# A change to a kernel

A Trainium2 kernel in Tile for eight cores. Each change is traced through the code before it is run; then its result is given, and at the end why.

## The inputs

From the reference program:

~~~python
D_MODEL = 2048
BATCH = 1
SEQ = 256
DEPTH = 1
CHUNK = 64
PLE_DIM = 256
EPS = 1e-6
GLA_HEADS = 4
GLA_DK = D_MODEL // (2 * GLA_HEADS)
GLA_DV = D_MODEL // GLA_HEADS
GLA_LOWRANK = 16
GLA_TAU = 16.0
DN_HEADS = 16
DN_DK = D_MODEL // DN_HEADS
DN_DV = D_MODEL // DN_HEADS
DN_CONV = 4
D_FF = 4 * D_MODEL
GLA_QK = GLA_HEADS * GLA_DK
GLA_V = GLA_HEADS * GLA_DV
DN_QK = DN_HEADS * DN_DK
DN_V = DN_HEADS * DN_DV
DN_QKV = 2 * DN_QK + DN_V
IN_SPLITS = (GLA_QK, GLA_QK, GLA_V, GLA_V, GLA_LOWRANK, DN_QKV, DN_V, DN_HEADS, DN_HEADS, D_MODEL, D_MODEL)
D_IN = 2 * GLA_QK + 2 * GLA_V + GLA_LOWRANK + DN_QKV + DN_V + 2 * DN_HEADS + 2 * D_MODEL
kernel_name = "hybrid_gla_gated_deltanet_block"
_first_inputs = setup_float32
~~~

The reference program's inputs, by name, type and shape, before any split over the cores:

~~~text
x: bfloat16 [1, 256, 2048]
p: bfloat16 [1, 1, 256, 256]
g_mix: bfloat16 [1, 2048]
w_in: bfloat16 [1, 2048, 18480]
gla_w2: bfloat16 [1, 16, 1024]
gla_b: bfloat16 [1, 1024]
gla_norm: bfloat16 [1, 512]
dn_conv: bfloat16 [1, 4, 6144]
dn_a_log: bfloat16 [1, 16]
dn_dt_bias: bfloat16 [1, 16]
dn_norm: bfloat16 [1, 128]
w_out: bfloat16 [1, 2048, 2048]
g_mlp: bfloat16 [1, 2048]
w_up: bfloat16 [1, 2048, 8192]
w_down: bfloat16 [1, 8192, 2048]
g_ple: bfloat16 [1, 2048]
w_ple_gate: bfloat16 [1, 2048, 2048]
w_ple_proj: bfloat16 [1, 256, 2048]
g_final: bfloat16 [2048]
~~~

## The kernel

This version passes the check below.

~~~python
import numpy as np
import concourse.bass as bass
from concourse import mybir
A = mybir.AluOpType
AF = mybir.ActivationFunctionType
F32 = mybir.dt.float32
F16 = mybir.dt.float16
BF = mybir.dt.bfloat16
AX = ("core_a", "core_b", "hbm")
PAIR = ("core_a", "core_b")
GROUPS = [list(range(8))]
EPS = 1e-6
LIM = 40.0
C_GQ, C_GK, C_GV, C_GG, C_LR = 0, 1024, 2048, 4096, 6144
C_DQ, C_DZ, C_DA, C_DB, C_GA, C_GB = 6160, 12304, 14352, 14368, 14384, 16432
def input_shard_spec():
    return {
        "w_out": (None, None, AX),
        "w_up": (None, None, AX),
        "w_down": (None, AX, None),
        "w_ple_gate": (None, None, AX),
        "w_ple_proj": (None, None, AX),
        "g_mlp": (None, AX),
        "g_ple": (None, AX),
        "g_final": (AX,),
        "dn_a_log": (None, AX),
        "dn_dt_bias": (None, AX),
        "gla_w2": (None, None, PAIR),
        "gla_b": (None, PAIR),
    }
def _const_table():
    j = np.arange(128)[:, None]
    i = np.arange(128)[None, :]
    one = np.ones((128, 128), np.float32)
    parts = [
        (i >= j).astype(np.float32), one,
        ((i // 16 == j // 16) & (i > j)).astype(np.float32),
        ((i // 32 == j // 32) & (i // 16 != j // 16)).astype(np.float32),
        ((i // 64 == j // 64) & (i // 32 != j // 32)).astype(np.float32),
        (i // 64 != j // 64).astype(np.float32),
    ]
    return np.concatenate(parts, axis=1).astype(np.float16)
def kernel(tc, ins, outs):
    nc = tc.nc
    with tc.sbuf_pool(name="keep", bufs=1) as keep, tc.sbuf_pool(name="work", bufs=2) as work, \
            tc.sbuf_pool(name="wts", bufs=8) as wts, tc.sbuf_pool(name="bigs", bufs=2) as bigs, \
            tc.psum_pool(name="pacc", bufs=3) as pacc, tc.psum_pool(name="psm", bufs=2) as psm, \
            tc.psum_pool(name="psd", bufs=3) as psd:
        _body(tc, nc, ins, outs, keep, work, wts, bigs, pacc, psm, psd)
def _body(tc, nc, ins, outs, keep, work, wts, bigs, pacc, psm, psd):
    V, S, G, T = nc.vector, nc.scalar, nc.gpsimd, nc.tensor
    def kt(shape, dt, name):
        return keep.tile(shape, dt, name=name)
    def wt(shape, dt, tag, bufs=None):
        return work.tile(shape, dt, name=tag, tag=tag, bufs=bufs)
    def wslot(shape):
        return wts.tile(shape, BF, name="w", tag="w")
    def big(shape, dt):
        return bigs.tile(shape, dt, name="big", tag="big")
    def m2(shape, dt):
        return keep.tile(shape, dt, name="m2", tag="m2", bufs=6)
    def pa(shape=(128, 2, 256), dt=F32):
        return pacc.tile(list(shape), dt, name="acc", tag="acc")
    def ps(shape, dt=F32):
        return psm.tile(list(shape), dt, name="sm", tag="sm")
    def pd(shape, dt=F32):
        return psd.tile(list(shape), dt, name="dn", tag="dn")
    S.preload_act_table_set("natural_log_exp_and_others")
    gall = [kt([8, 128], F32, f"gall{b}") for b in range(2)]
    landa = [kt([128, 8, 256], BF, f"landa{b}") for b in range(2)]
    landb = [kt([128, 8, 256], BF, f"landb{b}") for b in range(2)]
    mall = [t[:].bitcast(F16) for t in landa]
    yr = fall = landa
    a2 = a3 = landb
    s2 = [kt([8, 128], F32, f"s2{b}") for b in range(2)]
    s3 = [kt([8, 128], F32, f"s3{b}") for b in range(2)]
    fsa = [kt([128, 8, 1], F32, f"fsa{b}") for b in range(2)]
    outs_all = [t[:] for l in (gall, landa, landb, s2, s3, fsa) for t in l]
    ctx = tc.collective(replica_groups=GROUPS, shared_outs=outs_all, sems=12)
    cc = ctx.__enter__()
    sem_i = iter(cc.sems)
    def send(*items, **kw):
        sem = next(sem_i)
        tot = 0
        for dst, src, pat, kind in items:
            tot += cc.remote_dma_broadcast_einops(dst[:], src, remote_sem=sem, **{kind: pat})
        return lambda: cc.wait_inc(sem, tot, acquire=[i[0][:] for i in items])
    x = ins["x"][0]
    xs = big([128, 2, 2048], BF)
    for b in range(2):
        nc.sync.dma_start(out=xs[:, b, :], in_=x[b * 128:(b + 1) * 128, :])
    grow = kt([16, 128], BF, "grow")
    S.dma_start(out=grow[:], in_=ins["g_mix"][0].rearrange("(k p) -> k p", p=128))
    pid = nc.sync.partition_id()
    vpid = nc.vector.partition_id()
    id32 = kt([128, 128], F32, "id32")
    G.memset(id32[:], 0.0)
    G.affine_select(out=id32[:], in_=id32[:], compare_op=A.not_equal, fill=1.0, base=0, pattern=[[-1, 128]], channel_multiplier=1)
    id16 = kt([128, 128], F16, "id16")
    V.tensor_copy(id16[:], id32[:])
    idb = kt([128, 128], BF, "idb")
    V.tensor_copy(idb[:], id32[:])
    w_in = ins["w_in"][0]
    wtile = {}
    def wrows(ap):
        return ap.rearrange("(k p) c -> p k c", p=128)
    def load_w(name, base, hd=False):
        t = wslot([128, 16, 256])
        off = (pid // 2) * 256 + base if hd else pid * 256 + base
        nc.sync.dma_start(out=t[:], in_=wrows(w_in[:, bass.ds(off, 256)]))
        wtile[name] = t
    def small(shape, name, src, dt=BF, dst=None):
        t = kt(shape, dt, name)
        nc.sync.dma_start(out=t[:], in_=src)
        return t
    load_w("dk", C_DQ + 2048)
    wsm = kt([128, 16, 48], BF, "wsm")
    nc.sync.dma_start(out=wsm[:, :, 0:16], in_=wrows(w_in[:, C_LR:C_LR + 16]))
    nc.sync.dma_start(out=wsm[:, :, 16:48], in_=wrows(w_in[:, C_DA:C_DA + 32]))
    glabr = small([2, 128], "glabr", ins["gla_b"][0].rearrange("(k p) -> k p", p=128))
    w2 = small([16, 256], "w2", ins["gla_w2"][0])
    dtb = small([128, 2], "dtb", ins["dn_dt_bias"][0:1, :].to_broadcast([128, 2]))
    alog = small([128, 2], "alog", ins["dn_a_log"][0:1, :].to_broadcast([128, 2]))
    crow = [kt([4, 256], BF, f"crow{part}") for part in range(3)]
    def load_conv(part):
        nc.sync.dma_start(out=crow[part][:], in_=ins["dn_conv"][0][:, bass.ds(pid * 256 + part * 2048, 256)])
    load_conv(1)
    load_w("dq", C_DQ)
    ctab = nc.inline_tensor(_const_table())
    c16 = small([128, 768], "c16", ctab[:, :], F16)
    load_conv(0)
    load_conv(2)
    load_w("dv", C_DQ + 4096)
    load_w("gk", C_GK, True)
    seltab = nc.inline_tensor(np.array([[1.0 if r // 2 == c // 2 else 0.0 for r in range(8)] for c in range(8)], np.float32), name="seltab")
    selc = small([8, 1], "selc", seltab[bass.ds(pid, 1), :].rearrange("a b -> b a"), F32)
    load_w("gq", C_GQ, True)
    load_w("gv", C_GV)
    vrow = kt([7, 128], BF, "vrow")
    nc.sync.dma_start(out=vrow[4:6, :],
                      in_=ins["gla_norm"][0:1, bass.ds((pid % 2) * 256, 256)].rearrange("a (k p) -> (a k) p", p=128))
    nc.sync.dma_start(out=vrow[6:7, :], in_=ins["dn_norm"][0:1, :])
    nc.sync.dma_start(out=vrow[0:2, :], in_=ins["g_mlp"][0].rearrange("(k p) -> k p", p=128))
    nc.sync.dma_start(out=vrow[2:4, :], in_=ins["g_ple"][0].rearrange("(k p) -> k p", p=128))
    load_w("z", C_DZ)
    nrm = kt([128, 640], BF, "nrm")
    nc.sync.dma_start(out=nrm[:, 0:512], in_=ins["gla_norm"][0:1, :].to_broadcast([128, 512]))
    nc.sync.dma_start(out=nrm[:, 512:640], in_=ins["dn_norm"][0:1, :].to_broadcast([128, 128]))
    load_w("gb", C_GB)
    xo = small([128, 2, 256], "xo", x[:, bass.ds(pid * 256, 256)].rearrange("(b p) c -> p b c", p=128))
    load_w("gg", C_GG)
    pp = small([128, 2, 256], "pp", ins["p"][0, 0].rearrange("(b p) c -> p b c", p=128))
    wpj = small([128, 2, 256], "wpj", wrows(ins["w_ple_proj"][0]))
    load_w("ga", C_GA)
    gfb = small([128, 256], "gfb", ins["g_final"][:].rearrange("(a c) -> a c", a=1).to_broadcast([128, 256]))
    wo = wslot([128, 16, 256])
    nc.sync.dma_start(out=wo[:], in_=wrows(ins["w_out"][0]))
    wu = [wslot([128, 16, 256]) for _ in range(4)]
    for q in range(4):
        nc.sync.dma_start(out=wu[q][:], in_=wrows(ins["w_up"][0][:, q * 256:(q + 1) * 256]))
    wd = [wslot([128, 8, 512]) for _ in range(4)]
    for q in range(4):
        nc.sync.dma_start(out=wd[q][:], in_=wrows(ins["w_down"][0][:, q * 512:(q + 1) * 512]))
    wg = wslot([128, 16, 256])
    nc.sync.dma_start(out=wg[:], in_=wrows(ins["w_ple_gate"][0]))
    onesb = kt([128, 128], BF, "onesb")
    V.memset(onesb[:], 1.0)
    ones32 = kt([8, 128], F32, "ones32")
    V.memset(ones32[:], 1.0)
    epsc = kt([128, 4], F32, "epsc")
    V.memset(epsc[:, 0:1], EPS)
    V.memset(epsc[:, 1:2], 1.0)
    V.memset(epsc[:, 2:3], -0.5 * float(np.log(128.0)))
    V.memset(epsc[:, 3:4], -0.5)
    eps_ap = epsc[:, 0:1]
    one_ap = epsc[:, 1:2]
    pgm = ps([128, 16], BF)
    T.transpose(pgm[:], grow[:], idb[0:16, 0:16])
    gmix = kt([128, 16], F32, "gmix")
    V.tensor_copy(gmix[:], pgm[:])
    hT = big([128, 16, 256], F16)
    junk = [wt([128, 1024], BF, "ke") for i in range(2)]
    ss0 = kt([128, 2, 2], F32, "ss0")
    r0 = kt([128, 2], F32, "r0")
    dg = kt([128, 2, 128], F16, "dg")
    for b in range(2):
        S.activation(junk[0][:], xs[:, b, 0:1024], AF.Square, scale=2048.0 ** -0.5, accum_out=ss0[:, b, 0:1])
        V.scalar_tensor_tensor(junk[1][:], xs[:, b, 1024:2048], 1.0 / 2048, xs[:, b, 1024:2048], A.mult, A.mult, accum_out=ss0[:, b, 1:2])
        V.tensor_scalar(r0[:, b:b + 1], ss0[:, b, 0:1], ss0[:, b, 1:2], EPS, A.add, A.add)
        G.tensor_tensor(r0[:, b:b + 1], r0[:, b:b + 1], epsc[:, 3:4], A.pow)
        V.tensor_scalar(dg[:, b, :], id16[:], r0[:, b:b + 1], None, A.mult)
        for q in range(4):
            pt = (ps, pd, pa, pd)[q]((128, 4, 128))
            for k in range(4):
                c = (q * 4 + k) * 128
                T.matmul(pt[:, k, :], xs[:, b, c:c + 128], dg[:, b, :], start=True, stop=True)
            hs = slice(b * 128, b * 128 + 128)
            if q % 2 == 0:
                V.tensor_tensor(hT[:, q * 4:q * 4 + 4, hs], pt[:], gmix[:, q * 4:q * 4 + 4].unsqueeze(2).to_broadcast([128, 4, 128]), A.mult)
            else:
                for k in range(4):
                    S.activation(hT[:, q * 4 + k, hs], pt[:, k, :], AF.Copy, scale=gmix[:, q * 4 + k:q * 4 + k + 1])
    U32 = kt([128, 256], F32, "U32")
    V.tensor_copy(U32[:], c16[:, 0:256])
    INCL = c16[:, 0:256]
    BD16 = c16[:, 256:384]
    OFFM = [c16[:, 384 + 128 * l:512 + 128 * l] for l in range(3)]
    def projT(name):
        w = wtile[name]
        acc = pa()
        for t in range(2):
            for k in range(16):
                T.matmul(acc[:, t, :], w[:, k, t * 128:(t + 1) * 128], hT[:, k, :], start=(k == 0), stop=(k == 15))
        return acc
    def proj_rows(name):
        w = wtile[name]
        acc = pa()
        for b in range(2):
            for k in range(16):
                T.matmul(acc[:, b, :], hT[:, k, b * 128:(b + 1) * 128], w[:, k, :], start=(k == 0), stop=(k == 15))
        return acc
    psml = ps([128, 2, 48])
    for b in range(2):
        for k in range(16):
            T.matmul(psml[:, b, :], hT[:, k, b * 128:(b + 1) * 128], wsm[:, k, :], start=(k == 0), stop=(k == 15))
    sm = kt([128, 2, 20], F32, "smp")
    V.tensor_copy(sm[:, :, 0:16], psml[:, :, 0:16])
    V.tensor_copy(sm[:, :, 16:18], psml[:, :, bass.ds(vpid * 2 + 16, 2)])
    V.tensor_copy(sm[:, :, 18:20], psml[:, :, bass.ds(vpid * 2 + 32, 2)])
    av = kt([128, 2, 2], F32, "av")
    V.tensor_tensor(av[:], sm[:, :, 16:18], dtb[:].unsqueeze(1).to_broadcast([128, 2, 2]), A.add)
    sp = kt([128, 2, 2], F32, "sp")
    S.activation(sp[:], av[:], AF.Abs)
    S.activation(sp[:], sp[:], AF.Exp, scale=-1.0)
    S.activation(sp[:], sp[:], AF.Ln, bias=one_ap)
    V.scalar_tensor_tensor(sp[:], av[:], 0.0, sp[:], A.max, A.add)
    ea = kt([128, 2], F32, "ea")
    S.activation(ea[:], alog[:], AF.Exp)
    gt = kt([128, 2, 2], F32, "gt")
    V.scalar_tensor_tensor(gt[:], sp[:], -1.0, ea[:].unsqueeze(1).to_broadcast([128, 2, 2]), A.mult, A.mult)
    be = kt([128, 2, 2], F32, "be")
    V.tensor_scalar(be[:], sm[:, :, 18:20], -LIM, None, A.max)
    S.activation(be[:], be[:], AF.Exp, scale=-1.0)
    S.activation(be[:], be[:], AF.Ln, bias=one_ap)
    S.activation(be[:], be[:], AF.Exp, scale=-1.0)
    pgc = ps([128, 2, 2])
    T.matmul(pgc[:, 0, :], U32[:, 0:128], gt[:, 0, :], start=True, stop=True)
    T.matmul(pgc[:, 1, :], U32[:, 128:256], gt[:, 0, :], start=True, stop=False)
    T.matmul(pgc[:, 1, :], U32[:, 0:128], gt[:, 1, :], start=False, stop=True)
    gcol = kt([128, 2, 2], F32, "gcol")
    V.tensor_copy(gcol[:], pgc[:])
    E16 = []
    for hd in range(2):
        pgb = ps([128, 256])
        T.matmul(pgb[:, 0:128], gt[:, 0, hd:hd + 1].to_broadcast([128, 128]), U32[:, 0:128], start=True, stop=True)
        T.matmul(pgb[:, 128:256], gt[:, 0, hd:hd + 1].to_broadcast([128, 128]), U32[:, 128:256], start=True, stop=False)
        T.matmul(pgb[:, 128:256], gt[:, 1, hd:hd + 1].to_broadcast([128, 128]), U32[:, 0:128], start=False, stop=True)
        row = []
        for b in range(2):
            W = 256 - 128 * b
            d = wt([128, 256], F32, "dd")
            V.tensor_scalar(d[:, 0:W], pgb[:, 128 * b:256], gcol[:, b, hd:hd + 1], 0.0, A.subtract, A.min)
            e = kt([128, W], F16, f"E{hd}{b}")
            S.activation(d[:, 0:W], d[:, 0:W], AF.Exp)
            G.tensor_tensor(e[:], d[:, 0:W], INCL[:, 0:W], A.mult)
            row.append(e)
        E16.append(row)
    pgb_ = ps([128, 2], BF)
    T.transpose(pgb_[:], glabr[:], idb[0:2, 0:2])
    glab = kt([128, 2], F32, "glab")
    V.tensor_copy(glab[:], pgb_[:])
    lrT = kt([16, 256], F16, "lrT")
    plr = ps([16, 256])
    for b in range(2):
        T.transpose(plr[:, b * 128:(b + 1) * 128], sm[:, b, 0:16], id32[:])
    V.tensor_copy(lrT[:], plr[:])
    pf = ps([128, 2, 256])
    for t in range(2):
        T.matmul(pf[:, t, :], w2[:, t * 128:(t + 1) * 128], lrT[:], start=True, stop=True)
    lg = wt([128, 2, 256], F32, "lg", 1)
    mn = wt([128, 2, 256], F32, "mn", 1)
    cum = m2([128, 2, 256], F32)
    for t in range(2):
        S.activation(lg[:, t, :], pf[:, t, :], AF.Abs, bias=glab[:, t:t + 1])
        V.tensor_scalar(mn[:, t, :], pf[:, t, :], glab[:, t:t + 1], 0.0, A.add, A.min)
    S.activation(lg[:], lg[:], AF.Exp, scale=-1.0)
    S.activation(lg[:], lg[:], AF.Ln, bias=one_ap)
    for t in range(2):
        V.tensor_tensor_scan(cum[:, t, :], mn[:, t, :], lg[:, t, :], 0.0, A.add, A.subtract)
    cw = kt([128, 2, 12], F32, "cw")
    def conv_part(name, part, scale):
        pcv = ps([128, 2, 4], BF)
        for t in range(2):
            T.transpose(pcv[:, t, :], crow[part][:, t * 128:(t + 1) * 128], idb[0:4, 0:4])
        V.tensor_scalar(cw[:, :, part * 4:part * 4 + 4], pcv[:], scale, None, A.mult)
        acc = projT(name)
        zc = wt([128, 2, 260], F32, "zc", 2)
        V.memset(zc[:, :, 0:3], 0.0)
        S.copy(zc[:, :, 3:259], acc[:])
        c = wt([128, 2, 256], F32, "cv")
        for t in range(2):
            S.activation(c[:, t, :], acc[:, t, :], AF.Copy, scale=cw[:, t, part * 4 + 3:part * 4 + 4])
            for tap in range(3):
                V.scalar_tensor_tensor(c[:, t, :], zc[:, t, tap:tap + 256], cw[:, t, part * 4 + tap:part * 4 + tap + 1],
                                       c[:, t, :], A.mult, A.add)
        return c
    c = conv_part("dk", 1, 1.0)
    kf = kt([128, 2, 256], F16, "kf")
    e = wt([128, 2, 256], F32, "ce", 1)
    V.tensor_scalar(e[:], c[:], -LIM, None, A.max)
    S.activation(e[:], e[:], AF.Exp, scale=-1.0)
    S.activation(e[:], e[:], AF.Ln, bias=one_ap)
    S.activation(e[:], e[:], AF.Exp, scale=-1.0)
    V.tensor_tensor(kf[:], c[:], e[:], A.mult)
    ksq = wt([128, 2, 256], BF, "csq", 1)
    S.activation(ksq[:], kf[:], AF.Square)
    pks = pd([128, 2, 2])
    for b in range(2):
        for hd in range(2):
            T.matmul(pks[:, b, hd:hd + 1], ksq[:, hd, b * 128:(b + 1) * 128], onesb[:, 0:1], start=True, stop=True)
    rk = kt([128, 2, 2], F32, "rk")
    S.activation(rk[:], pks[:], AF.Ln, bias=eps_ap)
    last_ln = S.activation(rk[:], rk[:], AF.Exp, scale=-0.5)
    nrk = kt([128, 2, 2], F32, "nrk")
    V.tensor_scalar(nrk[:], rk[:], -1.0, None, A.mult)
    wk = kt([128, 2, 2], F16, "wk")
    V.tensor_tensor(wk[:], rk[:], be[:], A.mult)
    pbw = pd([128, 2, 256])
    for hd in range(2):
        for b in range(2):
            T.matmul(pbw[:, hd, b * 128:(b + 1) * 128], wk[:, b, hd:hd + 1].to_broadcast([128, 128]), id16[:], start=True, stop=True)
    kb = kt([128, 2, 256], F16, "kb")
    V.tensor_tensor(kb[:], kf[:], pbw[:], A.mult)
    NT = [kt([128, 2, 256 - 128 * b], F16, f"NT{b}") for b in range(2)]
    for b in range(2):
        W = 256 - 128 * b
        pk = pd([128, 2, W])
        for hd in range(2):
            T.matmul(pk[:, hd, :], kf[:, hd, b * 128:(b + 1) * 128], kb[:, hd, b * 128:256], start=True, stop=True)
            V.scalar_tensor_tensor(NT[b][:, hd, :], pk[:, hd, :], nrk[:, b, hd:hd + 1], E16[hd][b][:], A.mult, A.mult)
    def pair_mm(l0, r0_, l1, r1_):
        p = pd([128, 2, 2, 128])
        for hd in range(2):
            T.matmul(p[:, hd, 0, :], l0(hd), r0_(hd), start=True, stop=True)
            T.matmul(p[:, hd, 1, :], l1(hd), r1_(hd), start=True, stop=True)
        return p
    I4 = id16[:].unsqueeze(1).unsqueeze(1).to_broadcast([128, 2, 2, 128])
    XT = []
    st = []
    for b in range(2):
        P = wt([128, 2, 2, 128], F16, f"P{b}")
        V.tensor_tensor(P[:, :, 1, :], NT[b][:, :, 0:128], BD16.unsqueeze(1).to_broadcast([128, 2, 128]), A.mult)
        pt = pd([128, 2, 128], F16)
        for hd in range(2):
            T.transpose(pt[:, hd, :], P[:, hd, 1, :], id16[:])
        S.copy(P[:, :, 0, :], pt[:])
        offs = []
        for l in range(3):
            o = kt([128, 2, 128], F16, f"off{b}{l}")
            G.tensor_tensor(o[:], NT[b][:, :, 0:128], OFFM[l].unsqueeze(1).to_broadcast([128, 2, 128]), A.mult)
            offs.append(o)
        X = wt([128, 2, 2, 128], F16, f"X{b}")
        V.tensor_tensor(X[:], P[:], I4, A.add)
        st.append([P, X, offs])
    for it in range(4):
        for b in range(2):
            P, X, offs = st[b]
            if it > 0:
                px = pair_mm(lambda h: X[:, h, 1, :], lambda h: P[:, h, 0, :], lambda h: P[:, h, 0, :], lambda h: X[:, h, 1, :])
                X2 = wt([128, 2, 2, 128], F16, f"X{b}")
                V.tensor_tensor(X2[:], px[:], X[:], A.add)
                st[b][1] = X2
            if it < 3:
                pp2 = pair_mm(lambda h: P[:, h, 1, :], lambda h: P[:, h, 0, :], lambda h: P[:, h, 0, :], lambda h: P[:, h, 1, :])
                P2 = wt([128, 2, 2, 128], F16, f"P{b}")
                S.copy(P2[:], pp2[:])
                st[b][0] = P2
    for l in range(3):
        for b in range(2):
            X, offs = st[b][1], st[b][2]
            py = pd([128, 2, 128])
            for hd in range(2):
                T.matmul(py[:, hd, :], offs[l][:, hd, :], X[:, hd, 0, :], start=True, stop=True)
            Y = wt([128, 2, 128], F16, f"Y{b}")
            S.copy(Y[:], py[:])
            if l < 2:
                px = pair_mm(lambda h: X[:, h, 1, :], lambda h: Y[:, h, :], lambda h: Y[:, h, :], lambda h: X[:, h, 1, :])
                X2 = wt([128, 2, 2, 128], F16, f"X{b}")
                V.tensor_tensor(X2[:], px[:], X[:], A.add)
                st[b][1] = X2
            else:
                px = pd([128, 2, 128])
                for hd in range(2):
                    T.matmul(px[:, hd, :], Y[:, hd, :], X[:, hd, 1, :], start=True, stop=True)
                XI = kt([128, 2, 128], F16, f"XI{b}")
                V.tensor_tensor(XI[:], px[:], X[:, :, 1, :], A.add)
                XT.append(XI)
    def conv_silu(name, part, out):
        c = conv_part(name, part, 0.5)
        e = wt([128, 2, 256], F32, "ce", 1)
        th = S.activation(e[:], c[:], AF.Tanh)
        tc.add_manual_dep(th.ins, last_ln.ins.name, mybir.DependencyInfo(mybir.DependencyClass.NoSync, mybir.DependencyReason.DATA), reason="act tables")
        V.scalar_tensor_tensor(out[:], e[:], 1.0, c[:], A.add, A.mult)
    qf = kt([128, 2, 256], F16, "qf")
    conv_silu("dq", 0, qf)
    qsq = kt([128, 2, 256], BF, "qsq")
    S.activation(qsq[:], qf[:], AF.Square, scale=(128 * EPS) ** 0.5)
    vf = kt([128, 2, 256], F16, "vf")
    conv_silu("dv", 2, vf)
    vr = kt([128, 2, 2, 128], F16, "vr")
    pvr = ps([128, 2, 2, 128], F16)
    for hd in range(2):
        for b in range(2):
            T.transpose(pvr[:, hd, b, :], vf[:, hd, b * 128:(b + 1) * 128], id16[:])
            S.activation(vr[:, hd, b, :], pvr[:, hd, b, :], AF.Copy, scale=be[:, b, hd:hd + 1])
    PT = [kt([128, 2, 256 - 128 * b], F16, f"PT{b}") for b in range(2)]
    for b in range(2):
        W = 256 - 128 * b
        pq = ps([128, 2, W])
        for hd in range(2):
            T.matmul(pq[:, hd, :], kf[:, hd, b * 128:(b + 1) * 128], qf[:, hd, b * 128:256], start=True, stop=True)
            V.scalar_tensor_tensor(PT[b][:, hd, :], pq[:, hd, :], rk[:, b, hd:hd + 1], E16[hd][b][:], A.mult, A.mult)
    refn = kt([128, 2, 4, 2], F32, "refn")
    V.memset(refn[:], 0.0)
    mid = cum[:].rearrange("p t (n c) -> p t n c", c=64)
    V.tensor_scalar(refn[:, :, :, 0], mid[:, :, :, 31], -1.0 / 16, None, A.mult)
    V.tensor_scalar(refn[:, :, :, 1], mid[:, :, :, 31], 1.0 / 16, None, A.mult)
    qe = wt([128, 2, 256], F32, "mn", 1)
    for t in range(2):
        for n in range(4):
            S.activation(qe[:, t, n * 64:(n + 1) * 64], cum[:, t, n * 64:(n + 1) * 64], AF.Exp, bias=refn[:, t, n, 0:1], scale=1.0 / 16)
    aq = projT("gq")
    qin = kt([128, 2, 256], BF, "qin")
    V.scalar_tensor_tensor(qin[:], aq[:], 1.0 / 16, qe[:], A.mult, A.mult)
    ak = projT("gk")
    gks = m2([128, 2, 256], F32)
    S.copy(gks[:], ak[:])
    kin = [kt([128, 2, 64 * (n + 1)], BF, f"kin{n}") for n in range(4)]
    for n in range(4):
        W = 64 * (n + 1)
        ke = wt([128, 2, 256], F32, "ke")
        for t in range(2):
            S.activation(ke[:, t, 0:W], cum[:, t, 0:W], AF.Exp, bias=refn[:, t, n, 1:2], scale=-1.0 / 16)
        V.tensor_tensor(kin[n][:], ke[:, :, 0:W], gks[:, :, 0:W], A.mult)
    av_ = proj_rows("gv")
    gv = kt([128, 2, 256], F16, "gv")
    S.copy(gv[:], av_[:])
    AT = kt([128, 2, 256], F16, "AT")
    psc = ps([128, 2, 256])
    V.memset(AT[:], 0.0)
    for n in range(4):
        for b in range(n // 2 + 1):
            r = min(128, 64 * (n + 1) - 128 * b)
            for t in range(2):
                T.matmul(psc[0:r, b, n * 64:(n + 1) * 64], kin[n][:, t, b * 128:b * 128 + r], qin[:, t, n * 64:(n + 1) * 64],
                         start=(t == 0), stop=(t == 1))
            if b < n // 2:
                V.tensor_copy(AT[:, b, n * 64:(n + 1) * 64], psc[:, b, n * 64:(n + 1) * 64])
            else:
                m = U32[0:r, (n % 2) * 64:(n % 2) * 64 + 64]
                V.tensor_tensor(AT[0:r, b, n * 64:(n + 1) * 64], psc[0:r, b, n * 64:(n + 1) * 64], m, A.mult)
    og = m2([128, 2, 256], F32)
    gwait = []
    for h in range(2):
        hs = slice(h * 128, h * 128 + 128)
        pog = ps([128, 2, 128])
        for t in range(2):
            for b in range(h + 1):
                T.matmul(pog[:, t, :], gv[:, b, t * 128:(t + 1) * 128], AT[:, b, hs], start=(b == 0), stop=(b == h))
        gsq = wt([128, 2, 128], BF, "csqh")
        S.activation(gsq[:], pog[:], AF.Square)
        V.tensor_copy(og[:, :, hs], pog[:])
        pgs = ps([1, 128])
        for t in range(2):
            T.matmul(pgs[:], onesb[:, 0:1], gsq[:, t, :], start=(t == 0), stop=(t == 1))
        gss = kt([1, 128], F32, f"gss{h}")
        V.tensor_copy(gss[:], pgs[:])
        w_ = send((gall[h], gss[:], "R p f -> S (R p) f", "repeat"))
        w_()
    pv = ps([128, 7], BF)
    T.transpose(pv[:], vrow[:], idb[0:7, 0:7])
    vcol = kt([128, 7], F32, "vcol")
    V.tensor_copy(vcol[:], pv[:])
    gmlp, gple, glan, dnn = vcol[:, 0:2], vcol[:, 2:4], vcol[:, 4:6], vcol[:, 6:7]
    gmx = kt([128, 2], F32, "gmx")
    V.tensor_reduce(gmx[:, 0:1], nrm[:], axis=mybir.AxisListType.X, op=A.max, apply_absolute_value=True)
    V.tensor_scalar(gmx[:, 0:1], gmx[:, 0:1], 1e-30, None, A.max)
    V.reciprocal(gmx[:, 1:2], gmx[:, 0:1])
    nn = kt([128, 3], F32, "nn")
    V.tensor_scalar(nn[:, 0:2], glan, gmx[:, 1:2], 0.25, A.mult, A.mult)
    V.tensor_scalar(nn[:, 2:3], dnn, gmx[:, 1:2], 0.25, A.mult, A.mult)
    vn = [kt([128, 2, 128], F16, f"vn{b}") for b in range(2)]
    p1 = pd([128, 2, 128])
    for hd in range(2):
        T.matmul(p1[:, hd, :], XT[0][:, hd, :], vr[:, hd, 0, :], start=True, stop=True)
    V.tensor_copy(vn[0][:], p1[:])
    p2 = pd([128, 2, 128])
    for hd in range(2):
        T.matmul(p2[:, hd, :], NT[0][:, hd, 128:256], vn[0][:, hd, :], start=True, stop=True)
    rhs2 = kt([128, 2, 128], F16, "rhs2")
    V.tensor_tensor(rhs2[:], p2[:], vr[:, :, 1, :], A.add)
    p3 = pd([128, 2, 128])
    for hd in range(2):
        T.matmul(p3[:, hd, :], XT[1][:, hd, :], rhs2[:, hd, :], start=True, stop=True)
    V.tensor_copy(vn[1][:], p3[:])
    od = m2([128, 2, 256], F32)
    for h in range(2):
        hs = slice(h * 128, h * 128 + 128)
        pod = pd([128, 2, 128])
        for hd in range(2):
            T.matmul(pod[:, hd, :], vn[0][:, hd, :], PT[0][:, hd, hs], start=True, stop=(h == 0))
            if h:
                T.matmul(pod[:, hd, :], vn[1][:, hd, :], PT[1][:, hd, :], start=False, stop=True)
        osq = wt([128, 2, 128], BF, "csqh")
        S.activation(osq[:], pod[:], AF.Square, scale=128.0 ** -0.5)
        S.copy(od[:, :, hs], pod[:])
        pn = pd([128, 2])
        for hd in range(2):
            T.matmul(pn[:, hd:hd + 1], osq[:, hd, :], onesb[:, 0:1], start=True, stop=False)
            T.matmul(pn[:, hd:hd + 1], qsq[:, hd, hs], onesb[:, 0:1], start=False, stop=True)
        rd = kt([128, 2], F32, f"rd{h}")
        V.tensor_scalar(rd[:], pn[:], 128.0 * EPS * EPS, None, A.add)
        G.tensor_tensor(rd[:], rd[:], epsc[:, 3:4].to_broadcast([128, 2]), A.pow)
        prd = pd([128, 2, 128])
        for hd in range(2):
            T.matmul(prd[:, hd, :], rd[:, hd:hd + 1].to_broadcast([128, 128]), id32[:], start=True, stop=True)
        V.scalar_tensor_tensor(od[:, :, hs], od[:, :, hs], nn[:, 2:3], prd[:], A.mult, A.mult)
    for h in range(2):
        hs = slice(h * 128, h * 128 + 128)
        pgn = ps([128, 1])
        T.matmul(pgn[:], gall[h][:], selc[:], start=True, stop=True)
        rg = kt([128, 1], F32, f"rg{h}")
        V.tensor_scalar(rg[:], pgn[:], 1.0 / 512, EPS, A.mult, A.add)
        G.tensor_tensor(rg[:], rg[:], epsc[:, 3:4], A.pow)
        prg = ps([128, 128])
        T.matmul(prg[:], rg[:].to_broadcast([128, 128]), id32[:], start=True, stop=True)
        for t in range(2):
            V.scalar_tensor_tensor(og[:, t, hs], og[:, t, hs], nn[:, t:t + 1], prg[:], A.mult, A.mult)
    def proj_h(name, hs):
        w = wtile[name]
        acc = pa((128, 2, 128))
        for t in range(2):
            for k in range(16):
                T.matmul(acc[:, t, :], w[:, k, t * 128:(t + 1) * 128], hT[:, k, hs], start=(k == 0), stop=(k == 15))
        return acc
    def tanh_half(p):
        e = wt([128, 2, 128], F32, "eh", 3)
        S.activation(e[:], p[:], AF.Tanh, scale=0.5)
        return e
    mx = [kt([128, 2, 128], F16, f"mx{h}") for h in range(2)]
    for h in range(2):
        hs = slice(h * 128, h * 128 + 128)
        terms = []
        for sname, gname, o in (("z", "gb", od), ("gg", "ga", og)):
            p2_ = proj_h(sname, hs)
            e2 = tanh_half(p2_)
            mm = wt([128, 2, 128], F32, "h1", 3)
            V.scalar_tensor_tensor(mm[:], e2[:], 1.0, p2_[:], A.add, A.mult)
            V.tensor_tensor(mm[:], mm[:], o[:, :, hs], A.mult)
            p1_ = proj_h(gname, hs)
            e1 = tanh_half(p1_)
            V.scalar_tensor_tensor(mm[:], e1[:], 1.0, mm[:], A.add, A.mult)
            terms.append(mm)
        V.tensor_tensor(mx[h][:], terms[0][:], terms[1][:], A.add)
        send((mall[h], mx[h][:].rearrange("p t s -> p (t s)"), "R p f -> S p R f", "repeat"))()
    pxo = ps([128, 2, 256], BF)
    for t in range(2):
        for b in range(2):
            T.transpose(pxo[:, t, b * 128:(b + 1) * 128], xo[:, b, t * 128:(t + 1) * 128], idb[:])
    xoT = kt([128, 2, 256], BF, "xoT")
    V.tensor_copy(xoT[:], pxo[:])
    ppT = kt([128, 2, 256], BF, "ppT")
    ppp = ps([128, 2, 256], BF)
    for t in range(2):
        for b in range(2):
            T.transpose(ppp[:, t, b * 128:(b + 1) * 128], pp[:, b, t * 128:(t + 1) * 128], idb[:])
    V.tensor_copy(ppT[:], ppp[:])
    ppj = ps([128, 2, 256])
    for b in range(2):
        for k in range(2):
            T.matmul(ppj[:, b, :], ppT[:, k, b * 128:(b + 1) * 128], wpj[:, k, :], start=(k == 0), stop=(k == 1))
    prj_ = m2([128, 2, 256], F32)
    V.tensor_scalar(prj_[:], ppj[:], 0.5, None, A.mult)
    x2 = m2([128, 2, 256], F32)
    x3 = m2([128, 2, 256], F32)
    r2 = [kt([128, 128], F32, f"r2{h}") for h in range(2)]
    def gather_rows(xt, gcol_, hs, dst, dsum, label):
        pay = kt([128, 2, 128], BF, "pay" + label)
        for t in range(2):
            S.activation(pay[:, t, :], xt[:, t, hs], AF.Copy, scale=gcol_[:, t:t + 1])
        sq = wt([128, 2, 128], BF, "csqh")
        V.tensor_tensor(sq[:], xt[:, :, hs], xt[:, :, hs], A.mult)
        pss = ps([1, 128])
        for t in range(2):
            T.matmul(pss[:], onesb[:, 0:1], sq[:, t, :], start=(t == 0), stop=(t == 1))
        ssr = kt([1, 128], F32, "ssr" + label)
        V.tensor_copy(ssr[:], pss[:])
        send((dst, pay[:].rearrange("p t s -> p (t s)"), "R p f -> S p R f", "repeat"),
             (dsum, ssr[:], "R p f -> S (R p) f", "repeat"))()
    for h in range(2):
        hs = slice(h * 128, h * 128 + 128)
        pw = pa((128, 2, 128))
        for t in range(2):
            for k in range(16):
                T.matmul(pw[:, t, :], wo[:, k, t * 128:(t + 1) * 128], mall[h][:, k // 2, (k % 2) * 128:(k % 2) * 128 + 128], start=(k == 0), stop=(k == 15))
        V.scalar_tensor_tensor(x2[:, :, hs], pw[:], gmx[:, 0:1], xoT[:, :, hs], A.mult, A.add)
        gather_rows(x2, gmlp, hs, a2[h], s2[h], f"2{h}")
    u = [wt([128, 8, 128], BF, "cv") for h in range(2)]
    yp_ = big([128, 2, 8, 256], BF)
    yp = [yp_[:, h, :, :] for h in range(2)]
    for h in range(2):
        pr2 = ps([128, 128])
        prc = ps([128, 1])
        T.matmul(prc[:], s2[h][:], ones32[:, 0:1], start=True, stop=True)
        r2c = kt([128, 1], F32, f"r2c{h}")
        V.tensor_scalar(r2c[:], prc[:], 1.0 / 2048, EPS, A.mult, A.add)
        G.tensor_tensor(r2c[:], r2c[:], epsc[:, 3:4], A.pow)
        T.matmul(pr2[:], r2c[:].to_broadcast([128, 128]), id32[:], start=True, stop=True)
        V.tensor_copy(r2[h][:], pr2[:])
        for m in range(4):
            pu = pa((128, 2, 128))
            for t in range(2):
                for k in range(16):
                    T.matmul(pu[:, t, :], wu[m][:, k, t * 128:(t + 1) * 128], a2[h][:, k // 2, (k % 2) * 128:(k % 2) * 128 + 128], start=(k == 0), stop=(k == 15))
            tr = wt([128, 2, 128], F32, "h1", 3)
            V.scalar_tensor_tensor(tr[:], pu[:], 0.0, r2[h][:].unsqueeze(1).to_broadcast([128, 2, 128]), A.max, A.mult)
            S.activation(u[h][:, m * 2:m * 2 + 2, :], tr[:], AF.Square)
    prj, x3r = prj_, m2([128, 2, 256], F32)
    x4 = m2([128, 2, 256], F32)
    def down(h):
        for m in range(4):
            py = pa((128, 4, 128))
            for j in range(4):
                for k in range(8):
                    T.matmul(py[:, j, :], wd[m][:, k, j * 128:(j + 1) * 128], u[h][:, k, :], start=(k == 0), stop=(k == 7))
            for j in range(2):
                dst = yp_[:, h, m * 2 + j, :].rearrange("p (t s) -> p t s", t=2)
                if j == 0:
                    V.tensor_copy(dst, py[:, 0:2, :])
                else:
                    S.copy(dst, py[:, 2:4, :])
        send((yr[h], yp_[:, h, :, :], "R p S f -> S p R f", "rearrange"))()
    def reduce_y(h):
        hs = slice(h * 128, h * 128 + 128)
        psum = ps([128, 2, 128])
        for r in range(8):
            T.matmul(psum[:].rearrange("p t s -> p (t s)"), idb[:], yr[h][:, r, :], start=(r == 0), stop=(r == 7))
        V.tensor_tensor(x3[:, :, hs], psum[:], x2[:, :, hs], A.add)
        gather_rows(x3, gple, hs, a3[h], s3[h], f"3{h}")
        px3 = ps([128, 256])
        for t in range(2):
            T.transpose(px3[:, t * 128:(t + 1) * 128], x3[:, t, hs], id32[:])
        V.tensor_tensor(x3r[:, h, :], px3[:], prj[:, h, :], A.add)
    def side(b):
        pr3 = ps([128, 1])
        T.matmul(pr3[:], s3[b][:], ones32[:, 0:1], start=True, stop=True)
        r3 = kt([128, 1], F32, f"r3{b}")
        V.tensor_scalar(r3[:], pr3[:], 4.0 / 2048, 4.0 * EPS, A.mult, A.add)
        G.tensor_tensor(r3[:], r3[:], epsc[:, 3:4], A.pow)
        pgt = pa((128, 256))
        for k in range(16):
            T.matmul(pgt[:], a3[b][:, k // 2, (k % 2) * 128:(k % 2) * 128 + 128], wg[:, k, :], start=(k == 0), stop=(k == 15))
        e = wt([128, 256], F32, "h1", 3)
        S.activation(e[:], pgt[:], AF.Tanh, scale=r3[:])
        V.tensor_tensor(e[:], e[:], prj[:, b, :], A.mult)
        V.tensor_tensor(x4[:, b, :], e[:], x3r[:, b, :], A.add)
        fin = kt([128, 256], BF, f"fin{b}")
        fss = kt([128, 1], F32, f"fss{b}")
        V.tensor_tensor(fin[:], x4[:, b, :], gfb[:], A.mult)
        fj = wt([128, 256], F32, "h1", 3)
        S.activation(fj[:], x4[:, b, :], AF.Square, accum_out=fss[:])
        send((fall[b], fin[:], "R p f -> S p R f", "repeat"), (fsa[b], fss[:], "R p f -> S p R f", "repeat"))()
    def final(b):
        r4 = kt([128, 1], F32, f"r4{b}")
        V.tensor_reduce(r4[:], fsa[b][:].rearrange("p r o -> p (r o)"), axis=mybir.AxisListType.X, op=A.add)
        V.tensor_scalar(r4[:], r4[:], 1.0 / 2048, EPS, A.mult, A.add)
        G.tensor_tensor(r4[:], r4[:], epsc[:, 3:4], A.pow)
        ot = ot_[:, b, :]
        for q in range(2):
            src = fall[b][:, q * 4:q * 4 + 4, :].rearrange("p r c -> p (r c)")
            dst = ot[:, q * 1024:(q + 1) * 1024]
            if q == 0:
                V.tensor_scalar(dst, src, r4[:], None, A.mult)
            else:
                S.activation(dst, src, AF.Copy, scale=r4[:])
            nc.sync.dma_start(out=outs[0][0, b * 128:(b + 1) * 128, q * 1024:(q + 1) * 1024], in_=dst)
    ot_ = big([128, 2, 2048], BF)
    down(0)
    down(1)
    reduce_y(0)
    side(0)
    reduce_y(1)
    final(0)
    side(1)
    final(1)
    ctx.__exit__(None, None, None)
class _null:
    def __enter__(self):
        return self
    def __exit__(self, *a):
        return False
~~~

## The check

Each version is built for the chip and then run in the instruction-level simulator with its race detector on. The run must end, and the outputs must be finite and agree with the reference within bounds. A version can fail by a data race, a semaphore race, a deadlock, NaN or inf, wrong values, a read of memory that it has not written, or a refusal by the build. The simulator fills memory that was never written with NaN and refuses most reads of bytes that still belong to an earlier tile. Tile gives a tile its slot at its first write; tiles of one tag take their slots in the order in which the code first writes them, while other ready work may be reordered; a deadlock over slots is found when the kernel is built.

## Change 1, to the kernel above

~~~diff
--- before.py
+++ after.py
@@ -43,11 +43,11 @@
 def kernel(tc, ins, outs):
     nc = tc.nc
     with tc.sbuf_pool(name="keep", bufs=1) as keep, tc.sbuf_pool(name="work", bufs=2) as work, \
-            tc.sbuf_pool(name="wts", bufs=8) as wts, tc.sbuf_pool(name="bigs", bufs=2) as bigs, \
+            tc.sbuf_pool(name="wts", bufs=10) as wts, \
             tc.psum_pool(name="pacc", bufs=3) as pacc, tc.psum_pool(name="psm", bufs=2) as psm, \
             tc.psum_pool(name="psd", bufs=3) as psd:
-        _body(tc, nc, ins, outs, keep, work, wts, bigs, pacc, psm, psd)
-def _body(tc, nc, ins, outs, keep, work, wts, bigs, pacc, psm, psd):
+        _body(tc, nc, ins, outs, keep, work, wts, pacc, psm, psd)
+def _body(tc, nc, ins, outs, keep, work, wts, pacc, psm, psd):
     V, S, G, T = nc.vector, nc.scalar, nc.gpsimd, nc.tensor
     def kt(shape, dt, name):
         return keep.tile(shape, dt, name=name)
@@ -56,7 +56,7 @@
     def wslot(shape):
         return wts.tile(shape, BF, name="w", tag="w")
     def big(shape, dt):
-        return bigs.tile(shape, dt, name="big", tag="big")
+        return wts.tile(shape, dt, name="w", tag="w")
     def m2(shape, dt):
         return keep.tile(shape, dt, name="m2", tag="m2", bufs=6)
     def pa(shape=(128, 2, 256), dt=F32):
@@ -91,6 +91,12 @@
         nc.sync.dma_start(out=xs[:, b, :], in_=x[b * 128:(b + 1) * 128, :])
     grow = kt([16, 128], BF, "grow")
     S.dma_start(out=grow[:], in_=ins["g_mix"][0].rearrange("(k p) -> k p", p=128))
+    glabr = kt([2, 128], BF, "glabr")
+    S.dma_start(out=glabr[:], in_=ins["gla_b"][0].rearrange("(k p) -> k p", p=128))
+    w2 = kt([16, 256], BF, "w2")
+    S.dma_start(out=w2[:], in_=ins["gla_w2"][0])
+    dtb = kt([128, 2], BF, "dtb")
+    S.dma_start(out=dtb[:], in_=ins["dn_dt_bias"][0:1, :].to_broadcast([128, 2]))
     pid = nc.sync.partition_id()
     vpid = nc.vector.partition_id()
     id32 = kt([128, 128], F32, "id32")
@@ -113,23 +119,17 @@
         t = kt(shape, dt, name)
         nc.sync.dma_start(out=t[:], in_=src)
         return t
+    crow = kt([12, 256], BF, "crow")
+    for part in range(3):
+        nc.sync.dma_start(out=crow[part * 4:part * 4 + 4, :], in_=ins["dn_conv"][0][:, bass.ds(pid * 256 + part * 2048, 256)])
     load_w("dk", C_DQ + 2048)
     wsm = kt([128, 16, 48], BF, "wsm")
     nc.sync.dma_start(out=wsm[:, :, 0:16], in_=wrows(w_in[:, C_LR:C_LR + 16]))
     nc.sync.dma_start(out=wsm[:, :, 16:48], in_=wrows(w_in[:, C_DA:C_DA + 32]))
-    glabr = small([2, 128], "glabr", ins["gla_b"][0].rearrange("(k p) -> k p", p=128))
-    w2 = small([16, 256], "w2", ins["gla_w2"][0])
-    dtb = small([128, 2], "dtb", ins["dn_dt_bias"][0:1, :].to_broadcast([128, 2]))
     alog = small([128, 2], "alog", ins["dn_a_log"][0:1, :].to_broadcast([128, 2]))
-    crow = [kt([4, 256], BF, f"crow{part}") for part in range(3)]
-    def load_conv(part):
-        nc.sync.dma_start(out=crow[part][:], in_=ins["dn_conv"][0][:, bass.ds(pid * 256 + part * 2048, 256)])
-    load_conv(1)
     load_w("dq", C_DQ)
     ctab = nc.inline_tensor(_const_table())
     c16 = small([128, 768], "c16", ctab[:, :], F16)
-    load_conv(0)
-    load_conv(2)
     load_w("dv", C_DQ + 4096)
     load_w("gk", C_GK, True)
     seltab = nc.inline_tensor(np.array([[1.0 if r // 2 == c // 2 else 0.0 for r in range(8)] for c in range(8)], np.float32), name="seltab")
@@ -159,10 +159,11 @@
     for q in range(4):
         nc.sync.dma_start(out=wu[q][:], in_=wrows(ins["w_up"][0][:, q * 256:(q + 1) * 256]))
     wd = [wslot([128, 8, 512]) for _ in range(4)]
+    late = []
     for q in range(4):
-        nc.sync.dma_start(out=wd[q][:], in_=wrows(ins["w_down"][0][:, q * 512:(q + 1) * 512]))
+        late.append(nc.sync.dma_start(out=wd[q][:], in_=wrows(ins["w_down"][0][:, q * 512:(q + 1) * 512])))
     wg = wslot([128, 16, 256])
-    nc.sync.dma_start(out=wg[:], in_=wrows(ins["w_ple_gate"][0]))
+    late.append(nc.sync.dma_start(out=wg[:], in_=wrows(ins["w_ple_gate"][0])))
     onesb = kt([128, 128], BF, "onesb")
     V.memset(onesb[:], 1.0)
     ones32 = kt([8, 128], F32, "ones32")
@@ -195,7 +196,7 @@
                 c = (q * 4 + k) * 128
                 T.matmul(pt[:, k, :], xs[:, b, c:c + 128], dg[:, b, :], start=True, stop=True)
             hs = slice(b * 128, b * 128 + 128)
-            if q % 2 == 0:
+            if q % 2 == 0 or (q == 1 and b == 1):
                 V.tensor_tensor(hT[:, q * 4:q * 4 + 4, hs], pt[:], gmix[:, q * 4:q * 4 + 4].unsqueeze(2).to_broadcast([128, 4, 128]), A.mult)
             else:
                 for k in range(4):
@@ -205,6 +206,17 @@
     INCL = c16[:, 0:256]
     BD16 = c16[:, 256:384]
     OFFM = [c16[:, 384 + 128 * l:512 + 128 * l] for l in range(3)]
+    cw = kt([128, 2, 12], F32, "cw")
+    pcv = ps([128, 2, 12], BF)
+    for t in range(2):
+        T.transpose(pcv[:, t, :], crow[:, t * 128:(t + 1) * 128], idb[0:12, 0:12])
+    V.tensor_scalar(cw[:, :, 0:4], pcv[:, :, 0:4], 0.5, None, A.mult)
+    V.tensor_copy(cw[:, :, 4:8], pcv[:, :, 4:8])
+    V.tensor_scalar(cw[:, :, 8:12], pcv[:, :, 8:12], 0.5, None, A.mult)
+    pgb_ = ps([128, 2], BF)
+    T.transpose(pgb_[:], glabr[:], idb[0:2, 0:2])
+    glab = kt([128, 2], F32, "glab")
+    V.tensor_copy(glab[:], pgb_[:])
     def projT(name):
         w = wtile[name]
         acc = pa()
@@ -243,6 +255,19 @@
     S.activation(be[:], be[:], AF.Exp, scale=-1.0)
     S.activation(be[:], be[:], AF.Ln, bias=one_ap)
     S.activation(be[:], be[:], AF.Exp, scale=-1.0)
+    def conv_part(name, part):
+        acc = projT(name)
+        zc = wt([128, 2, 260], F32, "zc", 2)
+        V.memset(zc[:, :, 0:3], 0.0)
+        S.copy(zc[:, :, 3:259], acc[:])
+        c = wt([128, 2, 256], F32, "cv")
+        for t in range(2):
+            S.activation(c[:, t, :], acc[:, t, :], AF.Copy, scale=cw[:, t, part * 4 + 3:part * 4 + 4])
+            for tap in range(3):
+                V.scalar_tensor_tensor(c[:, t, :], zc[:, t, tap:tap + 256], cw[:, t, part * 4 + tap:part * 4 + tap + 1],
+                                       c[:, t, :], A.mult, A.add)
+        return c
+    c = conv_part("dk", 1)
     pgc = ps([128, 2, 2])
     T.matmul(pgc[:, 0, :], U32[:, 0:128], gt[:, 0, :], start=True, stop=True)
     T.matmul(pgc[:, 1, :], U32[:, 128:256], gt[:, 0, :], start=True, stop=False)
@@ -251,7 +276,7 @@
     V.tensor_copy(gcol[:], pgc[:])
     E16 = []
     for hd in range(2):
-        pgb = ps([128, 256])
+        pgb = pd([128, 256])
         T.matmul(pgb[:, 0:128], gt[:, 0, hd:hd + 1].to_broadcast([128, 128]), U32[:, 0:128], start=True, stop=True)
         T.matmul(pgb[:, 128:256], gt[:, 0, hd:hd + 1].to_broadcast([128, 128]), U32[:, 128:256], start=True, stop=False)
         T.matmul(pgb[:, 128:256], gt[:, 1, hd:hd + 1].to_broadcast([128, 128]), U32[:, 0:128], start=False, stop=True)
@@ -265,10 +290,6 @@
             G.tensor_tensor(e[:], d[:, 0:W], INCL[:, 0:W], A.mult)
             row.append(e)
         E16.append(row)
-    pgb_ = ps([128, 2], BF)
-    T.transpose(pgb_[:], glabr[:], idb[0:2, 0:2])
-    glab = kt([128, 2], F32, "glab")
-    V.tensor_copy(glab[:], pgb_[:])
     lrT = kt([16, 256], F16, "lrT")
     plr = ps([16, 256])
     for b in range(2):
@@ -287,24 +308,6 @@
     S.activation(lg[:], lg[:], AF.Ln, bias=one_ap)
     for t in range(2):
         V.tensor_tensor_scan(cum[:, t, :], mn[:, t, :], lg[:, t, :], 0.0, A.add, A.subtract)
-    cw = kt([128, 2, 12], F32, "cw")
-    def conv_part(name, part, scale):
-        pcv = ps([128, 2, 4], BF)
-        for t in range(2):
-            T.transpose(pcv[:, t, :], crow[part][:, t * 128:(t + 1) * 128], idb[0:4, 0:4])
-        V.tensor_scalar(cw[:, :, part * 4:part * 4 + 4], pcv[:], scale, None, A.mult)
-        acc = projT(name)
-        zc = wt([128, 2, 260], F32, "zc", 2)
-        V.memset(zc[:, :, 0:3], 0.0)
-        S.copy(zc[:, :, 3:259], acc[:])
-        c = wt([128, 2, 256], F32, "cv")
-        for t in range(2):
-            S.activation(c[:, t, :], acc[:, t, :], AF.Copy, scale=cw[:, t, part * 4 + 3:part * 4 + 4])
-            for tap in range(3):
-                V.scalar_tensor_tensor(c[:, t, :], zc[:, t, tap:tap + 256], cw[:, t, part * 4 + tap:part * 4 + tap + 1],
-                                       c[:, t, :], A.mult, A.add)
-        return c
-    c = conv_part("dk", 1, 1.0)
     kf = kt([128, 2, 256], F16, "kf")
     e = wt([128, 2, 256], F32, "ce", 1)
     V.tensor_scalar(e[:], c[:], -LIM, None, A.max)
@@ -396,7 +399,7 @@
                 V.tensor_tensor(XI[:], px[:], X[:, :, 1, :], A.add)
                 XT.append(XI)
     def conv_silu(name, part, out):
-        c = conv_part(name, part, 0.5)
+        c = conv_part(name, part)
         e = wt([128, 2, 256], F32, "ce", 1)
         th = S.activation(e[:], c[:], AF.Tanh)
         tc.add_manual_dep(th.ins, last_ln.ins.name, mybir.DependencyInfo(mybir.DependencyClass.NoSync, mybir.DependencyReason.DATA), reason="act tables")
@@ -587,7 +590,7 @@
     def gather_rows(xt, gcol_, hs, dst, dsum, label):
         pay = kt([128, 2, 128], BF, "pay" + label)
         for t in range(2):
-            S.activation(pay[:, t, :], xt[:, t, hs], AF.Copy, scale=gcol_[:, t:t + 1])
+            p_ = S.activation(pay[:, t, :], xt[:, t, hs], AF.Copy, scale=gcol_[:, t:t + 1])
         sq = wt([128, 2, 128], BF, "csqh")
         V.tensor_tensor(sq[:], xt[:, :, hs], xt[:, :, hs], A.mult)
         pss = ps([1, 128])
@@ -597,6 +600,7 @@
         V.tensor_copy(ssr[:], pss[:])
         send((dst, pay[:].rearrange("p t s -> p (t s)"), "R p f -> S p R f", "repeat"),
              (dsum, ssr[:], "R p f -> S (R p) f", "repeat"))()
+        return p_
     for h in range(2):
         hs = slice(h * 128, h * 128 + 128)
         pw = pa((128, 2, 128))
@@ -604,31 +608,35 @@
             for k in range(16):
                 T.matmul(pw[:, t, :], wo[:, k, t * 128:(t + 1) * 128], mall[h][:, k // 2, (k % 2) * 128:(k % 2) * 128 + 128], start=(k == 0), stop=(k == 15))
         V.scalar_tensor_tensor(x2[:, :, hs], pw[:], gmx[:, 0:1], xoT[:, :, hs], A.mult, A.add)
-        gather_rows(x2, gmlp, hs, a2[h], s2[h], f"2{h}")
+        p_ = gather_rows(x2, gmlp, hs, a2[h], s2[h], f"2{h}")
+    for d_ in late[1:]:
+        tc.add_manual_dep(d_.ins, p_.ins.name, mybir.DependencyInfo(mybir.DependencyClass.Sync, mybir.DependencyReason.DATA), reason="exchange first")
     u = [wt([128, 8, 128], BF, "cv") for h in range(2)]
     yp_ = big([128, 2, 8, 256], BF)
-    yp = [yp_[:, h, :, :] for h in range(2)]
-    for h in range(2):
-        pr2 = ps([128, 128])
+    def up(h):
         prc = ps([128, 1])
         T.matmul(prc[:], s2[h][:], ones32[:, 0:1], start=True, stop=True)
         r2c = kt([128, 1], F32, f"r2c{h}")
         V.tensor_scalar(r2c[:], prc[:], 1.0 / 2048, EPS, A.mult, A.add)
         G.tensor_tensor(r2c[:], r2c[:], epsc[:, 3:4], A.pow)
-        T.matmul(pr2[:], r2c[:].to_broadcast([128, 128]), id32[:], start=True, stop=True)
-        V.tensor_copy(r2[h][:], pr2[:])
         for m in range(4):
             pu = pa((128, 2, 128))
             for t in range(2):
                 for k in range(16):
                     T.matmul(pu[:, t, :], wu[m][:, k, t * 128:(t + 1) * 128], a2[h][:, k // 2, (k % 2) * 128:(k % 2) * 128 + 128], start=(k == 0), stop=(k == 15))
+            if m == 0:
+                pr2 = ps([128, 128])
+                T.matmul(pr2[:], r2c[:].to_broadcast([128, 128]), id32[:], start=True, stop=True)
+                V.tensor_copy(r2[h][:], pr2[:])
             tr = wt([128, 2, 128], F32, "h1", 3)
             V.scalar_tensor_tensor(tr[:], pu[:], 0.0, r2[h][:].unsqueeze(1).to_broadcast([128, 2, 128]), A.max, A.mult)
             S.activation(u[h][:, m * 2:m * 2 + 2, :], tr[:], AF.Square)
+    up(0)
+    up(1)
     prj, x3r = prj_, m2([128, 2, 256], F32)
     x4 = m2([128, 2, 256], F32)
-    def down(h):
-        for m in range(4):
+    def down(h, ms):
+        for m in ms:
             py = pa((128, 4, 128))
             for j in range(4):
                 for k in range(8):
@@ -639,6 +647,7 @@
                     V.tensor_copy(dst, py[:, 0:2, :])
                 else:
                     S.copy(dst, py[:, 2:4, :])
+    def send_y(h):
         send((yr[h], yp_[:, h, :, :], "R p S f -> S p R f", "rearrange"))()
     def reduce_y(h):
         hs = slice(h * 128, h * 128 + 128)
@@ -685,13 +694,16 @@
                 S.activation(dst, src, AF.Copy, scale=r4[:])
             nc.sync.dma_start(out=outs[0][0, b * 128:(b + 1) * 128, q * 1024:(q + 1) * 1024], in_=dst)
     ot_ = big([128, 2, 2048], BF)
-    down(0)
-    down(1)
+    down(0, range(4))
+    send_y(0)
+    down(1, range(2))
     reduce_y(0)
+    down(1, range(2, 4))
+    send_y(1)
     side(0)
     reduce_y(1)
+    side(1)
     final(0)
-    side(1)
     final(1)
     ctx.__exit__(None, None, None)
 class _null:
~~~

### Trace

1. The diff, in order.
- Pools: `wts` goes from 8 to 10 bufs. `bigs` is dropped, and `big()` now draws from `wts` with tag "w".
- `glabr`, `w2` and `dtb` move to the scalar DMA queue.
- `crow` becomes one [12, 256] tile filled by three DMAs ahead of `load_w("dk", ...)`.
- `late` collects five DMAs: four into `wd` and one into `wg`.
- One hT evacuation (q == 1, b == 1) moves from scalar to vector.
- `cw`, `pcv` and `glab` are built early. `conv_part` loses its scale argument and moves up. `pgb` moves from `ps` to `pd`.
- `gather_rows` returns `p_`. `late[1:]` gets a manual dependency on `p_`.
- The up loop becomes `up(h)`, with `pr2` built inside m == 0. `yp` is removed.
- `down` takes a range, `send_y` is split off, and the tail is reordered.

2. Space. Bytes per partition on tag "w":
- a weight [128,16,256] BF is 8192, and wd [128,8,512] BF is 8192;
- xs [128,2,2048] BF is 8192, and hT [128,16,256] F16 is 8192;
- yp_ [128,2,8,256] BF is 8192, and ot_ is 8192.

The old total was 8 + 2 slots of 8192, and the new one is 10 slots of 8192. The sum is unchanged, and each tile fits its slot exactly.

3. Order of first writes on tag "w", read from the code:
- xs (1), by the two x DMAs;
- dk 2, dq 3, dv 4, gk 5, gq 6, gv 7, z 8, gb 9, gg 10, ga 11;
- wo 12, wu 13 to 16, wd 17 to 20, wg 21;
- hT 22, whose `tile()` call and first write, `V.tensor_tensor(hT[:, q * 4:q * 4 + 4, hs], pt[:], ...)`, both stand after the wg DMA;
- yp_ 23, ot_ 24.

Formerly hT was only the second tile of its own tag, with two slots, so it never stood behind a weight.

4. Does hT get a slot? Ten slots go to xs and dk through gg. These are DMA loads with no producers on the chip, so all ten can be taken at the start. Number 11, ga, needs a release. The weights dk through gg are read only by `projT`, `proj_rows` and `proj_h`, and every one of those takes `hT[:, k, ...]` as its other operand. None of the nine can be released before hT is written. Only xs might be.

5. Suppose xs is released. Its slot goes to ga, the next first write in code order. Then wo (12) needs dk to finish, dk needs hT, and hT (22) stands behind wo. The cycle is: hT's slot waits for wo's first write, wo waits for a release of dk, and dk's release waits for `T.matmul(acc[:, t, :], w[:, k, ...], hT[:, k, :], ...)`. Nothing in the diff moves hT's first write ahead of the loads.

6. Would a looser order, letting hT overtake the waiting loads, escape? hT would then need xs's slot, so xs must be fully read without any hT write. The reads of xs are the `T.matmul(pt[:, k, :], xs[:, b, c:c + 128], dg[:, b, :], ...)` calls into `(ps, pd, pa, pd)[q]`, each tile 4·128·4 = 2048 bytes, one bank.
- Over both b values this takes 2 `ps`, 4 `pd` and 2 `pa` tiles.
- `psd` has 3 bufs. Tiles b0q1, b0q3 and b1q1 fill it.
- The fourth, b1q3, needs one of them evacuated, and every evacuation writes hT.

So the last xs matmuls wait on hT and xs is not released first. With the ten slots filled by ready loads, even that freedom does not help.

7. The late dependencies. The pattern `add_manual_dep(th.ins, last_ln.ins.name, ...)` makes its first argument follow the second, so `late[1:]` (wd1 to wd3 and wg) must follow `p_`, the h == 1 payload copy in `gather_rows`. `p_` depends on x2, then on `mall`, `mx` and `proj_h`, and so on hT. In the first-write order hT stands after wg. That is a second closed loop over the same tag: wg after `p_`, `p_` after hT, hT after wg. It would hold with any number of slots under that order.

8. Convolution rows. Does the merged transpose keep each part's values? `crow` rows part*4 to part*4+3 are written by three DMAs and read after them. A [12,128] slice with `idb[0:12, 0:12]` gives [128,12] in BF, matching `pcv[:, t, :]`. Scales of 0.5, 1 and 0.5 reach columns 0:4, 4:8 and 8:12, the former part scales. The values agree.

9. `glabr`, `w2` and `dtb` are declared under the same names before any read, and `idb` is filled before both early transposes. `pgb` as [128, 256] F32 is 1024 bytes, inside one `pd` bank. The rows of `d` and `e` still read it before release.

10. `up(h)`: `pr2` is written inside m == 0 before `r2[h]` is copied, and `tr` reads `r2[h]` afterwards for every m. `r2c` is computed before the loop. The order of definitions holds.

11. Tail: `down(1, range(2))`, `reduce_y(0)`, `down(1, range(2, 4))`, then `send_y(1)` fills all eight destinations of h = 1 before sending. `send_y(0)` follows the full `down(0, ...)`. `side(1)` follows `reduce_y(1)`, which writes x3 and sends a3[1]. No value is read before its producer. Semaphore count: 2 (gall) + 2 (mall) + 2 (a2) + 2 (yr) + 2 (a3) + 2 (fall) = 12, equal to `sems=12`.

12. Ranking. The values, shapes and semaphores examined hold. The slot cycle of steps 4 to 7 does not depend on timing: hT stands twenty-second in a ten-slot tag whose earlier weights can only be released by reading hT. The forecast is a deadlock over slots, found when the kernel is built.

Verdict before the run: it deadlocks (chance of passing: 5 in 100).

### Result

The version deadlocked.

~~~text
concourse.bass_interp.DeadlockException: Deadlock detected!
Tile zc_777 (needed by I-778, InstMemset from kernel.py::261) is waiting for a slot of tag 'zc' (without tag= or offset=, a tile's tag is its name) of pool 'work' (bufs=2); all of that tag's slots are held by zc_407, zc_726.
Tile dn_299 (needed by I-300, InstMatmult from kernel.py::197) is waiting for a slot of tag 'dn' (without tag= or offset=, a tile's tag is its name) of pool 'psd' (bufs=3); all of that tag's slots are held by dn_252, dn_267, dn_287.
Tile sm_311 (needed by I-312, InstMatmult from kernel.py::212) is waiting for a slot of tag 'sm' (without tag= or offset=, a tile's tag is its name) of pool 'psm' (bufs=2); all of that tag's slots are held by sm_246, sm_281.
Tile w_198 (needed by I-199, InstDMACopy from kernel.py::116) is waiting for a slot of tag 'w' (without tag= or offset=, a tile's tag is its name) of pool 'wts' (bufs=10); all of that tag's slots are held by w_128, w_156, w_163, w_168, w_170, w_174, w_176, w_183, w_188, w_192.
If the tiles on a line above must be live at the same time, raise bufs= for their tag or give some of them another tag.
Core 0, ins I-203, InstDMACopy from kernel.py::157 deadlocked waiting for instruction I-199, InstDMACopy from kernel.py::116 to start in instruction I-203
Core 0, ins I-208, InstDMACopy from kernel.py::160 deadlocked waiting for instruction I-203, InstDMACopy from kernel.py::157 to start in instruction I-208
Core 0, ins I-209, InstDMACopy from kernel.py::160 deadlocked waiting for instruction I-208, InstDMACopy from kernel.py::160 to start in instruction I-209
Core 0, ins I-210, InstDMACopy from kernel.py::160 deadlocked waiting for instruction I-209, InstDMACopy from kernel.py::160 to start in instruction I-210
Core 0, ins I-216, InstDMACopy from kernel.py::164 deadlocked waiting for instruction I-211, InstDMACopy from kernel.py::160 to start in instruction I-216
[cut]
~~~

## Trying a fix

Steps 4, 5 and 7 found it: `w_198` is `ga`, eleventh on tag 'w'; its ten slots are held by `xs` and nine weights, while `hT` stands twenty-second. I-203 (`wo`) waits on I-199. `hT` must claim a slot before the weights.

~~~diff
--- before.py
+++ after.py
@@ -90,4 +90,6 @@
     for b in range(2):
         nc.sync.dma_start(out=xs[:, b, :], in_=x[b * 128:(b + 1) * 128, :])
+    hT = big([128, 16, 256], F16)
+    V.memset(hT[:, 0, 0:1], 0.0)
     grow = kt([16, 128], BF, "grow")
     S.dma_start(out=grow[:], in_=ins["g_mix"][0].rearrange("(k p) -> k p", p=128))
@@ -180,5 +182,4 @@
     gmix = kt([128, 16], F32, "gmix")
     V.tensor_copy(gmix[:], pgm[:])
-    hT = big([128, 16, 256], F16)
     junk = [wt([128, 1024], BF, "ke") for i in range(2)]
     ss0 = kt([128, 2, 2], F32, "ss0")
~~~

The small memset gives `hT` the second slot, leaving eight for `dk` to `gb`. Then `xs` frees `gg`, `dk` frees `ga`, and the projections free the slots up to `wg`; `yp_` and `ot_` follow `wo` and `wu[0]`. The payload copy no longer depends on a tile behind `wg`. The slot size is unchanged. The main risk is the manual edge from early DMAs to the later `p_`, or a fault in the reordered tail that the deadlock hid. Chance of passing: 77 in 100.

The patched version passed the check.

The run confirms the order: with `hT` second in the tag, the edges to `p_` and the new tail pass too; the patched version was not run on a chip. It cures the fault and gives up only the load of `gg` at the start. "`hT` must claim a slot before the weights" is too strong: place ten, ahead of `gg`, would do. Step 5 supposes `xs` released, but the message still shows it held; step 6 explains that.

## Why change 1 failed

The rule that decides is stated with the check: a tile takes its slot at its first write, and tiles of one tag are first written in code order. Before the change `hT` was the second tile of a two-slot tag that held no weights (`xs`, `hT`, `yp_`, `ot_`), which protected the same lines. The small memset is a real write, so it claims the slot; the evacuations then overwrite the zeroed column.

On a chip. The build stops while the instructions are being ordered, so no program exists and nothing reaches a chip.

The trace in hindsight. The trace's forecast was right. Steps 3, 4 and 6 decided it: `hT` twenty-second, nine weights freed only through `hT`, `xs` pinned by the fourth "dn" tile. The result settles step 4's doubt "Only xs might be": `xs` is still held, so step 5's supposition never arises.

Step 6 is false where it takes the `T.matmul(pt[:, k, :], ...)` calls for all the reads of `xs`: the `AF.Square` activation and the `V.scalar_tensor_tensor` into `junk` read it too. Neither waits on `hT`, so the matmul of the fourth "dn" tile still pins `xs`.

Step 9 is false: "The rows of `d` and `e` still read it". Only the `V.tensor_scalar` that first writes `d` reads `pgb`; `e` is made from `d` and `INCL`.

Step 12 is false where it says that the "earlier weights can only be released by reading hT". That holds for dk to ga; `wo`, `wu`, `wd` and `wg` are multiplied with `mall`, `a2`, `u` and `a3`.

Step 7's second loop was not tested alone. The patched version keeps the dependencies on `p_` and passes, which agrees with the step: the loop needed `hT` after `wg`, and `hT` no longer stands there.

To carry over. When a tile moves onto a tag shared with prefetched loads, list that tag's first writes in code order and check that neither that tile nor any tile ahead of it needs a release, or another instruction, that can come only through that tile. Moving the `tile()` call alone does not claim a slot; a write does.
